# A change to a kernel

A Trainium2 kernel in Tile. Each change is traced through the code before it is run; then its result is given, and at the end why.

## The inputs

From the reference program:

~~~python
D_MODEL = 2048
BATCH = 1
SEQ = 512
DEPTH = 1
MIX_WIDTH = D_MODEL
MLA_WIDTH = D_MODEL // 2
HGRN_WIDTH = MIX_WIDTH - MLA_WIDTH
MLA_HEADS = 8
MLA_V_DIM = MLA_WIDTH // MLA_HEADS
MLA_NOPE_DIM = 128
MLA_ROPE_DIM = 64
MLA_Q_RANK = D_MODEL // 4
MLA_KV_RANK = D_MODEL // 8
ROPE_BASE = 10000.0
Q_BLOCK = 128
HGRN_HEADS = 8
HGRN_KEY_DIM = 128
HGRN_VAL_DIM = HGRN_WIDTH // HGRN_HEADS
HGRN_QK_WIDTH = HGRN_HEADS * HGRN_KEY_DIM
HGRN_CHUNK = 64
D_FF = 4 * D_MODEL
NORM_EPS = 1e-6
N_MOD = 6
IN_WIDTH = MLA_Q_RANK + MLA_KV_RANK + MLA_ROPE_DIM + 3 * HGRN_QK_WIDTH + 2 * HGRN_WIDTH
kernel_name = "hymba_mla_hgrn2_adaln_encoder_layer"
_drawn_inputs = setup_inputs
def setup_inputs(seed: int = 0) -> dict:
    key = jax.random.key(seed)
    ks = jax.random.split(key, 24)
    f32 = jnp.float32
    def nrm(k, shape, fan_in, s=1.0):
        return jax.random.normal(k, shape, f32) * (s * fan_in ** -0.5)
    def gain(k, shape):
        return 1.0 + 0.05 * jax.random.normal(k, shape, f32)
    offs = jax.random.randint(ks[2], (BATCH, 1), 0, 1024, dtype=jnp.int32)
    positions = (jnp.arange(SEQ, dtype=jnp.int32)[None, :] + offs).astype(jnp.int32)
    return {
        "x": jax.random.normal(ks[0], (BATCH, SEQ, D_MODEL), f32),
        "c": jax.random.normal(ks[1], (BATCH, D_MODEL), f32),
        "positions": positions,
        "w_mod": nrm(ks[3], (DEPTH, D_MODEL, N_MOD * D_MODEL), D_MODEL, 0.5),
        "b_mod": 0.01 * jax.random.normal(ks[4], (DEPTH, N_MOD * D_MODEL), f32),
        "pre_mix_g": gain(ks[5], (DEPTH, D_MODEL)),
        "post_mix_g": gain(ks[6], (DEPTH, D_MODEL)),
        "pre_mlp_g": gain(ks[7], (DEPTH, D_MODEL)),
        "post_mlp_g": gain(ks[8], (DEPTH, D_MODEL)),
        "w_in": nrm(ks[9], (DEPTH, D_MODEL, IN_WIDTH), D_MODEL),
        "q_norm_g": gain(ks[10], (DEPTH, MLA_Q_RANK)),
        "kv_norm_g": gain(ks[11], (DEPTH, MLA_KV_RANK)),
        "w_uq": nrm(ks[12], (DEPTH, MLA_Q_RANK, MLA_HEADS * (MLA_NOPE_DIM + MLA_ROPE_DIM)), MLA_Q_RANK),
        "w_ukv": nrm(ks[13], (DEPTH, MLA_KV_RANK, MLA_HEADS * (MLA_NOPE_DIM + MLA_V_DIM)), MLA_KV_RANK),
        "hgrn_norm_g": gain(ks[14], (DEPTH, HGRN_VAL_DIM)),
        "hgrn_lb_logits_fwd": 0.1 * jax.random.normal(ks[15], (DEPTH + 1, HGRN_QK_WIDTH), f32),
        "hgrn_lb_logits_bwd": 0.1 * jax.random.normal(ks[16], (DEPTH + 1, HGRN_QK_WIDTH), f32),
        "w_out": nrm(ks[17], (DEPTH, MIX_WIDTH, D_MODEL), MIX_WIDTH),
        "w_up": nrm(ks[18], (DEPTH, D_MODEL, D_FF), D_MODEL),
        "w_down": nrm(ks[19], (DEPTH, D_FF, D_MODEL), D_FF),
    }
def setup_inputs(seed=0):
    import zlib
    import numpy as np
    out = dict(_drawn_inputs(seed))
    spreads = {}
    factors = {'b_mod': 3.315,
     'post_mix_g': 3.703,
     'pre_mlp_g': 3.606,
     'post_mlp_g': 3.915,
     'q_norm_g': 8.0,
     'kv_norm_g': 8.0,
     'hgrn_norm_g': 17.537,
     'hgrn_lb_logits_fwd': 3.898,
     'hgrn_lb_logits_bwd': 4.306}
    for name, (base, spread) in spreads.items():
        noise = np.random.default_rng([zlib.crc32(name.encode()), seed]).standard_normal(out[name].shape)
        drawn = base * np.exp(spread * noise) if base else spread * noise
        out[name] = __import__('jax').numpy.asarray(drawn.astype(out[name].dtype))
    for name, factor in factors.items():
        out[name] = (out[name] * factor).astype(out[name].dtype)
    return out
~~~

## The kernel

This version passes the check below. Parts that the changes do not touch are left out, as marked.

~~~python
from contextlib import ExitStack
import numpy as np
import concourse.bass as bass
import concourse.tile as tile
from concourse import mybir
from concourse.masks import make_identity
from concourse._compat import with_exitstack
F32 = mybir.dt.float32
F32R = mybir.dt.float32r
I32 = mybir.dt.int32
U8 = mybir.dt.uint8
AF = mybir.ActivationFunctionType
ALU = mybir.AluOpType
AX = mybir.AxisListType
PSUM = bass.MemoryType.PSUM
DRAM = bass.MemoryType.DRAM
P = 128
S = 512
NT = S // P
D = 2048
KD = D // P
FF = 8192
HEADS = 8
EPS = 1e-6
O_Q, O_KV, O_HQ, O_FF, O_FB, O_HI, O_HG = 0, 512, 832, 1856, 2880, 3904, 4928
SM_SCALE = 192.0 ** -0.5
LEVELS = [1, 2, 4, 8, 16, 32, 64]
MAGIC = 12582912.0
PRI = 35
def _pieces(value, n):
    out, rest = [], np.float64(value)
    for _ in range(n):
        p = np.array([rest], np.float32)
        p.view(np.uint32)[:] &= np.uint32(0xFFFFF000)
        out.append(float(p[0]))
        rest = rest - np.float64(p[0])
    return out
@with_exitstack
def encoder_layer(ctx: ExitStack, tc: tile.TileContext, a, out):
    nc = tc.nc
    def pool(name, bufs=1, **kw):
        return tc.tile_pool(name=name, bufs=bufs, reuse_waits="tile", **kw)
    def ap(t, off, dims):
        return bass.AP(t.tensor, t.offset + off, [list(t.ap[0])] + [list(d) for d in dims])
    const = ctx.enter_context(pool("const"))
    stream = ctx.enter_context(pool("stream", 3))
    small = ctx.enter_context(pool("small", 2))
    banks = {}
    def psum(n_mm, n_sd):
        if banks:
            banks["ctx"].close()
        banks["ctx"] = ExitStack()
        banks["mm"] = banks["ctx"].enter_context(pool("mm", n_mm, space=PSUM))
        banks["sd"] = banks["ctx"].enter_context(pool("sd", n_sd, space=PSUM))
    psum(2, 2)
    ctx.callback(lambda: banks["ctx"].close())
    dram = ctx.enter_context(pool("dram", space=DRAM))
    x_d = a["x"][0]
    w_mod, w_in, w_uq, w_ukv = a["w_mod"][0], a["w_in"][0], a["w_uq"][0], a["w_ukv"][0]
    w_out, w_up, w_down = a["w_out"][0], a["w_up"][0], a["w_down"][0]
    x2_d = dram.tile([S, D], F32, name="x2_d")
    def mmt(name):
        return banks["mm"].tile([P, 512], F32, tag="mm", name=name)
    def sdt(name):
        return banks["sd"].tile([P, 512], F32, tag="sd", name=name)
    ident = const.tile([P, P], F32, name="ident")
    make_identity(nc, ident)
    ones = const.tile([P, P], F32, name="ones")
    nc.vector.memset(ones, 1.0)
    eps = const.tile([P, 1], F32, name="eps")
    nc.vector.memset(eps, EPS)
    cols = const.tile([P, 96], F32, name="cols")
    cols2 = const.tile([P, 38], F32, name="cols2")
    cond = const.tile([P, KD], F32, name="cond")
    lbA = const.tile([P, 16], F32, name="lbA")
    lbN = const.tile([P, 16], F32, name="lbN")
    lbB = const.tile([P, 16], F32, name="lbB")
    hgb = const.tile([P, P], F32, name="hgb")
    cosT = const.tile([P, NT, 64], F32, name="cosT")
    sinT = const.tile([P, NT, 64], F32, name="sinT")
    hs = const.tile([P, KD], F32, name="hs")
    hb = const.tile([P, KD], F32, name="hb")
    hs2 = const.tile([P, KD], F32, name="hs2")
    hb2 = const.tile([P, KD], F32, name="hb2")
    def rows(v, lo, hi):
        return v[0, lo * P:hi * P].rearrange("(r p) -> r p", p=P)
    with pool("setup") as sp:
        stc = sp.tile([16, P], F32, name="stc")
        st1 = sp.tile([96, P], F32, name="st1")
        st2 = sp.tile([38, P], F32, name="st2")
        with tc.high_priority(offset=40000):
            nc.scalar.dma_start(stc, rows(a["c"], 0, 16))
            nc.scalar.dma_start(st1[0:16, :], rows(a["pre_mix_g"], 0, 16))
            nc.scalar.dma_start(st1[16:32, :], rows(a["pre_mlp_g"], 0, 16))
            nc.scalar.dma_start(st1[32:64, :], rows(a["b_mod"], 0, 32))
            nc.scalar.dma_start(st1[64:96, :], rows(a["b_mod"], 48, 80))
            nc.scalar.dma_start(st2[0:4, :], rows(a["q_norm_g"], 0, 4))
            nc.scalar.dma_start(st2[4:6, :], rows(a["kv_norm_g"], 0, 2))
            nc.scalar.dma_start(st2[6:22, :], a["hgrn_lb_logits_fwd"].rearrange("l (h p) -> (l h) p", p=P))
            nc.scalar.dma_start(st2[22:38, :], a["hgrn_lb_logits_bwd"].rearrange("l (h p) -> (l h) p", p=P))
            nc.scalar.dma_start(hgb, a["hgrn_norm_g"][0:1, :].partition_broadcast(P)[:, 0, :])
        ps = sdt("ps_c")
        nc.tensor.transpose(ps[:, :16], stc, ident[:16, :16])
        th = sp.tile([P, KD], F32, name="cth")
        nc.scalar.activation(th, ps[:, :16], AF.Tanh, scale=0.5)
        nc.vector.scalar_tensor_tensor(cond, th, 1.0, ps[:, :16], ALU.add, ALU.mult)
        nc.vector.tensor_scalar(cond, cond, 0.5, None, ALU.mult)
        ps = sdt("ps_st1")
        nc.tensor.transpose(ps[:, :96], st1, ident[:96, :96])
        nc.vector.tensor_copy(cols, ps[:, :96])
        ps = sdt("ps_st2")
        nc.tensor.transpose(ps[:, :38], st2, ident[:38, :38])
        nc.vector.tensor_copy(cols2, ps[:, :38])
        lb = sp.tile([P, 16], F32, name="lb")
        mx = sp.tile([P, 16], F32, name="lmx")
        e0 = sp.tile([P, 16], F32, name="le0")
        e1 = sp.tile([P, 16], F32, name="le1")
        for d in range(2):
            l0 = cols2[:, 6 + 16 * d:14 + 16 * d]
            l1 = cols2[:, 14 + 16 * d:22 + 16 * d]
            o = slice(8 * d, 8 * d + 8)
            nc.vector.tensor_tensor(mx[:, o], l0, l1, ALU.max)
# ... lines 123 to 125 left out
        nc.scalar.activation(e1, e1, AF.Exp)
        nc.vector.tensor_tensor(e1, e1, e0, ALU.add)
        nc.vector.reciprocal(e1, e1)
        nc.vector.tensor_tensor(lb, e0, e1, ALU.mult)
        nc.vector.tensor_scalar(lbA, lb, -0.5, 0.5, ALU.mult, ALU.add)
        nc.vector.tensor_scalar(lbN, lb, 0.5, -0.5, ALU.mult, ALU.add)
        nc.vector.tensor_scalar(lbB, lb, 0.5, 0.5, ALU.mult, ALU.add)
    g_mix, g_mlp = cols[:, 0:16], cols[:, 16:32]
    b_sa, b_ca, b_sm, b_cm = cols[:, 32:48], cols[:, 48:64], cols[:, 64:80], cols[:, 80:96]
    gq, gkv = cols2[:, 0:4], cols2[:, 4:6]
    def rope_tables(sp):
        posi = sp.tile([P, NT], I32, name="posi")
        nc.scalar.dma_start(posi, a["positions"][0].rearrange("(t p) -> p t", p=P), allow_slow_non_contiguous=True)
        ifq = sp.tile([P, 32], F32, name="ifq")
        nc.scalar.dma_start(ifq, a["inv_freq"][0:1, :].partition_broadcast(P)[:, 0, :])
        posf = sp.tile([P, NT], F32, name="posf")
        nc.vector.tensor_copy(posf, posi)
        ang = sp.tile([P, NT, 32], F32, name="ang")
        nh = sp.tile([P, NT, 32], F32, name="nh")
        nl = sp.tile([P, NT, 32], F32, name="nl")
        for t in range(NT):
            nc.vector.tensor_scalar(ang[:, t, :], ifq, posf[:, t:t + 1], None, ALU.mult)
        inv2pi = float(np.float32(1.0 / (2.0 * np.pi)))
        nc.vector.tensor_scalar(nl, ang, inv2pi, MAGIC, ALU.mult, ALU.add)
        nc.vector.tensor_scalar(nl, nl, MAGIC, None, ALU.subtract)
        nc.vector.tensor_scalar(nh, nl, 1.0 / 2048.0, MAGIC, ALU.mult, ALU.add)
        nc.vector.tensor_scalar(nh, nh, MAGIC, 2048.0, ALU.subtract, ALU.mult)
        nc.vector.tensor_tensor(nl, nl, nh, ALU.subtract)
        for c in _pieces(2.0 * np.pi, 4):
            nc.vector.scalar_tensor_tensor(ang, nh, -c, ang, ALU.mult, ALU.add)
            nc.vector.scalar_tensor_tensor(ang, nl, -c, ang, ALU.mult, ALU.add)
        pi_lo = float(np.nextafter(np.float32(np.pi), np.float32(0)))
        nc.vector.tensor_scalar(ang, ang, pi_lo, -pi_lo, ALU.min, ALU.max)
        s1 = sp.tile([P, NT, 32], F32, name="s1")
        nc.scalar.activation(s1, ang, AF.Sin)
        sh = sp.tile([P, NT, 32], F32, name="shalf")
        nc.scalar.activation(sh, ang, AF.Sin, scale=0.5)
        nc.vector.tensor_copy(sinT[:, :, 32:64], s1)
        nc.vector.tensor_scalar(sinT[:, :, 0:32], s1, -1.0, None, ALU.mult)
        nc.vector.tensor_tensor(sh, sh, sh, ALU.mult)
        for o in (0, 32):
            nc.vector.tensor_scalar(cosT[:, :, o:o + 32], sh, -2.0, 1.0, ALU.mult, ALU.add)
    def load(pieces, nk, w, own=None):
        raw = own() if own else stream.tile([P, 1024], F32, tag="raw", name="raw", bufs=4)
        v = raw[:, :nk * w].rearrange("p (k n) -> p k n", k=nk)
        off = 0
        for src, n in pieces:
            nc.sync.dma_start(v[:, :, off:off + n], src)
            off += n
        return raw, v
    def split(raw, n):
        H = stream.tile([P, 1024], F32R, tag="wH", name="wH")
        nc.scalar.copy(H[:, :n], raw[:, :n])
        L = stream.tile([P, 1024], F32R, tag="wL", name="wL", bufs=2)
        nc.vector.tensor_tensor(L[:, :n], raw[:, :n], H[:, :n].bitcast(F32), ALU.subtract)
        return H, L
    def wslice(w, k0, nk, c0, n):
        return w[k0 * P:(k0 + nk) * P, c0:c0 + n].rearrange("(k p) n -> p k n", p=P)
    def chunk(pieces, nk, w):
        with tc.high_priority(offset=PRI):
            raw, _ = load(pieces, nk, w)
            H, L = split(raw, nk * w)
        return [t[:, :nk * w].rearrange("p (k n) -> p k n", k=nk) for t in (H, L)]
    def mm3(o, s_h, s_l, m_h, m_l, first, last):
        nc.tensor.matmul(o, s_h, m_h, start=first, stop=False)
        nc.tensor.matmul(o, s_h, m_l, start=False, stop=False)
        nc.tensor.matmul(o, s_l, m_h, start=False, stop=last)
    def hl(h_out, l_out, src):
        nc.scalar.copy(h_out, src)
        nc.vector.tensor_tensor(l_out, src, h_out.bitcast(F32), ALU.subtract)
    def rstd(r, ss, n):
        nc.scalar.activation(r, ss, AF.Sqrt, bias=eps[:, 0:1], scale=1.0 / n)
        nc.vector.reciprocal(r, r)
    def interleave(units, n):
        for _ in range(n):
            if units:
                units.pop(0)()
    def mod_block(accs, spans, fin, own=None):
        st = {}
        w = sum(n for _, n in spans)
        nk = 1024 // w
        def step(c):
            def run():
                with tc.high_priority(offset=PRI):
                    _, v = load([(wslice(w_mod, nk * c, nk, col, n), n) for col, n in spans], nk, w, own)
                    for k in range(nk):
                        kt = nk * c + k
                        if kt == 0:
                            st["acc"] = accs.tile([P, 1024], F32, tag="modacc", name="modacc", bufs=2)
                            nc.vector.tensor_scalar(st["acc"][:, :w], v[:, k, :], cond[:, 0:1], None, ALU.mult)
                        else:
                            nc.vector.scalar_tensor_tensor(st["acc"][:, :w], v[:, k, :], cond[:, kt:kt + 1],
                                                           st["acc"][:, :w], ALU.mult, ALU.add)
            return run
        def end():
            with tc.high_priority(offset=PRI):
                fin(st["acc"])
        return [step(c) for c in range(KD // nk)] + [end]
    def to_cols(h_b, h_s, b_b, b_s, g):
        def fin(acc):
            ps = sdt("modc")
            n = h_b.shape[-1]
            for j in range(2 * n):
                nc.tensor.matmul(ps[:, j:j + 1], acc[:, j * P:(j + 1) * P], ones[:, 0:1], start=True, stop=True)
            nc.vector.tensor_tensor(h_b, ps[:, 0:n], b_b, ALU.add)
            nc.vector.tensor_tensor(h_s, ps[:, n:2 * n], b_s, ALU.add)
            nc.vector.scalar_tensor_tensor(h_s, h_s, 1.0, g, ALU.add, ALU.mult)
        return fin
    def to_row(dst, col, gv, gcol):
        def fin(acc):
            for o in (0, 512):
                bb = gp.tile([P, 512], F32, tag="modb", name="modb", bufs=1)
                nc.sync.dma_start(bb, a["b_mod"][0:1, col + o:col + o + 512].partition_broadcast(P)[:, 0, :])
                gb = gp.tile([P, 512], F32, tag="modg", name="modg", bufs=1)
                nc.sync.dma_start(gb, gv[0:1, gcol + o:gcol + o + 512].partition_broadcast(P)[:, 0, :])
                ps = sdt("modr")
                nc.tensor.matmul(ps, ones, acc[:, o:o + 512], start=True, stop=True)
                d = dst[:, o:o + 512]
                nc.vector.tensor_tensor(d, ps, bb, ALU.add)
                nc.vector.tensor_tensor(d, d, gb, ALU.mult)
        return fin
    def blk(t, i):
        return t[:, 4 * i:4 * i + 4]
    with ExitStack() as ph:
        hp = ph.enter_context(pool("hp"))
        hH = hp.tile([P, KD, S], F32R, name="hH")
        hL = hp.tile([P, KD, S], F32R, name="hL")
        hg = ph.enter_context(pool("hg"))
        masks = hg.tile([P, len(LEVELS), P], U8, name="masks")
        mraw = stream.tile([P, 1024], F32, tag="raw", name="mkraw", bufs=4)
        mv = mraw[:, :len(LEVELS) * P].bitcast(I32).rearrange("p (l t) -> p l t", l=len(LEVELS))
        nc.sync.dma_start(mv, a["masks"].rearrange("l s t -> s l t"))
        nc.gpsimd.tensor_copy(masks, mv)
        gt_t = {}
        def q_tile():
            return hg.tile([P, S], F32, tag="q", name="q", bufs=2)
        def z_tile():
            return hg.tile([P, 2, S], F32, tag="z", name="z", bufs=2)
        def v_tile():
            return hg.tile([P, NT, 256], F32, tag="v", name="v", bufs=2)
        def gate_finish(t, g):
            th = hg.tile([P, S], F32, tag="q", name="gth", bufs=2)
            nc.scalar.activation(th, g[:, t, :], AF.Tanh, scale=0.5)
            nc.gpsimd.tensor_scalar(th, th, 0.5, 0.5, ALU.mult, ALU.add)
            nc.gpsimd.tensor_tensor(g[:, t, :], g[:, t, :], th, ALU.mult)
            gv = g[:, t, :].rearrange("p (h e) -> p h e", h=4)
            nc.gpsimd.tensor_tensor(gv, gv, hgb[:, None, :].broadcast_to([P, 4, P]), ALU.mult)
        def pair_pieces(kind, p, k0, nk):
            o1, o2 = (O_HQ, O_FF) if kind == "qf" else (O_FB, O_HI)
            return [(wslice(w_in, k0, nk, o1 + 256 * p, 256), 256), (wslice(w_in, k0, nk, o2 + 256 * p, 256), 256)]
        def group_pieces(gid, k0, nk):
            kind, p = gid
            if kind == "hg":
                return [(wslice(w_in, k0, nk, O_HG + 512 * p, 512), 512)], 512
            if kind == "ql":
                return [(wslice(w_in, k0, nk, O_Q, 512), 512)], 512
            if kind == "kv":
                return [(wslice(w_in, k0, nk, O_KV, 320), 320)], 320
            return pair_pieces(kind, p, k0, nk), 512
        def bank_mms(gid, n, o, kt, H, L, k, first, last):
            kind = gid[0]
            if kind in ("hg", "ql", "kv"):
                w = 320 if kind == "kv" else 512
                ts_ = slice(n * P, (n + 1) * P)
                mm3(o[:, :w], hH[:, kt, ts_], hL[:, kt, ts_], H[:, k, :], L[:, k, :], first, last)
            elif kind == "qf" or n < 2:
                ns = slice(n * P, (n + 1) * P)
                mm3(o, H[:, k, ns], L[:, k, ns], hH[:, kt, :], hL[:, kt, :], first, last)
            else:
                for t in (2 * n - 4, 2 * n - 3):
                    ts_ = slice(t * P, (t + 1) * P)
# ... lines 297 to 299 left out
        def group_mms(gid, pss, kt, H, L, k, first, last):
            for n in range(4):
                bank_mms(gid, n, pss[n], kt, H, L, k, first, last)
        def run_block(gid, k0, k1, units, per):
            pss = [mmt(f"g{gid[0]}{gid[1]}_{n}") for n in range(4)]
            for kt in range(k0, k1, 2):
                pcs, w = group_pieces(gid, kt, 2)
                H, L = chunk(pcs, 2, w)
                interleave(units, per)
                for n in range(4):
                    for k in range(2):
                        bank_mms(gid, n, pss[n], kt + k, H, L, k, kt + k == k0, kt + k == k1 - 1)
            return pss
        def start_block(gid, k0, k1, units, per, tiles):
# ... lines 314 to 318 left out
            for n, d in enumerate(acc_dst(gid, tiles)):
                ps = mmt(f"s{gid[0]}_{n}")
                for kt in range(k0, k1):
                    H, L = hl_[(kt - k0) // 2]
                    bank_mms(gid, n, ps, kt, H, L, kt % 2, kt == k0, kt == k1 - 1)
                with tc.high_priority(offset=PRI):
                    if k0 == 0:
                        nc.scalar.copy(d, ps)
                    else:
                        nc.vector.tensor_tensor(d, d, ps, ALU.add)
        def acc_dst(gid, tiles):
            kind = gid[0]
            if kind == "hg":
                return [tiles[gid][:, t, :] for t in range(NT)]
            if kind == "qf":
                q0, q1, z0, z1 = tiles[gid]
                return [q0, q1, z0[:, 0, :], z1[:, 0, :]]
            z0, z1, v = tiles[gid]
            return [z0[:, 1, :], z1[:, 1, :], v[:, 0:2, :].rearrange("p a b -> p (a b)"),
                    v[:, 2:4, :].rearrange("p a b -> p (a b)")]
        def evac_direct(gid, pss, tiles):
            d = acc_dst(gid, tiles)
            ctx_ = tc.high_priority(offset=PRI)
            ctx_.__enter__()
            for n in range(4):
                if gid[0] == "qf" and n >= 2 or gid[0] == "bi" and n < 2:
                    nc.scalar.activation(d[n], pss[n], AF.Tanh, scale=0.5)
                else:
                    nc.scalar.copy(d[n], pss[n])
            ctx_.__exit__(None, None, None)
        def hgrn_head(hd, q, z, v, j, gate):
            w = wk
            KR = w.tile([P, 2, S], F32, tag="KR", name="KR")
            QP = w.tile([P, 2, S], F32, tag="QP", name="QP")
            A = w.tile([P, NT, S], F32, tag="A", name="A")
# ... lines 354 to 358 left out
            M = w.tile([P, S], F32, tag="M", name="M", bufs=2)
# ... lines 360 to 367 left out
            for h in LEVELS + [128, 256]:
                if h < 128:
                    M = w.tile([P, S], F32, tag="M", name="M", bufs=2)
# ... lines 371 to 381 left out
                elif h == 128:
# ... lines 383 to 389 left out
                    nc.scalar.copy(ap(A, P, [[1280, 2], [384, 2], [1, P]]),
                                   ps.rearrange("p (x b i) -> p x b i", x=2, b=2))
                else:
                    for b in range(2):
                        ps = sdt("h256")
                        for s in range(2):
                            st = 2 * b + s
                            nc.tensor.matmul(ps[:, s * 256:(s + 1) * 256], KR[:, b, st * P:(st + 1) * P],
                                             QP[:, 1 - b, (1 - b) * 256:(2 - b) * 256], start=True, stop=True)
                        nc.scalar.copy(ap(A, 256 + 768 * b, [[S, 2], [1, 256]]), ps.rearrange("p (x i) -> p x i", x=2))
                np_ = nblk // 2
                if h < 256:
                    kv = ap(KR, 0, [[2 * h, np_], [S + h, 2], [1, h]])
                    if h == 1:
                        nc.vector.tensor_tensor(kv, kv, ap(z, 1, [[2, np_], [S - 1, 2], [0, 1]]), ALU.mult)
                        for d in range(2):
                            qv = QP[:, 1 - d, 1 - d::2]
                            nc.vector.tensor_tensor(qv, qv, z[:, d, d::2], ALU.mult)
                    else:
                        qv = ap(QP, 0, [[2 * h, np_], [S + h, 2], [1, h]])
                        nc.vector.tensor_tensor(kv, kv, ap(T, 1, [[2, np_], [nblk - 1, 2], [0, h]]), ALU.mult)
                        nc.vector.tensor_tensor(qv, qv, ap(T, nblk + 1, [[2, np_], [nblk - 1, 2], [0, h]]), ALU.mult)
                if h < 128:
                    odd = LEVELS.index(h) % 2
                    T2 = w.tile([P, 3, np_], F32, tag=f"T{2 + odd}", name="T2")
                    if h == 1:
                        zv = z.rearrange("p d (x i) -> p d x i", i=2)
                        nc.gpsimd.tensor_tensor(T2[:, 0:2, :], zv[:, :, :, 0], zv[:, :, :, 1], ALU.mult)
                        nc.gpsimd.tensor_tensor(T2[:, 2, :], zv[:, 0, :, 0], zv[:, 0, :, 1], ALU.mult)
                    else:
                        nc.gpsimd.tensor_tensor(T2, ap(T, 0, [[nblk, 3], [2, np_]]), ap(T, 1, [[nblk, 3], [2, np_]]),
                                                ALU.mult)
                    T = T2
                    nblk = np_
            ops = sdt("ho")
            for t in range(NT):
                for s in range(NT):
                    nc.tensor.matmul(ops[:, t * P:(t + 1) * P], A[:, s, t * P:(t + 1) * P],
                                     v[:, s, j * P:(j + 1) * P], start=(s == 0), stop=(s == NT - 1))
            r_t = w.tile([P, S], F32, tag="M", name="rt", bufs=2).rearrange("p (t e) -> p t e", t=NT)
            ss = small.tile([P, NT], F32, tag="ss", name="ss")
# ... lines 431 to 433 left out
            for t in range(NT):
                nc.vector.scalar_tensor_tensor(r_t[:, t, :], ops[:, t * P:(t + 1) * P], ss[:, t:t + 1],
                                               gate[:, t, (hd % 4) * P:(hd % 4 + 1) * P], ALU.mult, ALU.mult)
            ps = sdt("hT")
            for t in range(NT):
                nc.tensor.transpose(ps[:, t * P:(t + 1) * P], r_t[:, t, :], ident)
            hl(recH[:, :, hd, :], recL[:, :, hd, :], ps.rearrange("p (t s) -> p t s", t=NT))
        def hgrn_pair(p, tiles, raw):
            q0, q1, z0, z1 = tiles[("qf", p)]
            v = tiles[("bi", p)][2]
            for j, (q, z) in enumerate(((q0, z0), (q1, z1))):
                if raw:
                    nc.scalar.activation(z, z, AF.Tanh, scale=0.5)
                hgrn_head(2 * p + j, q, z, v, j, gt_t[p // 2])
        def pair_tiles(kind, p, tiles):
            if kind == "qf":
                tiles[("qf", p)] = [q_tile(), q_tile(), z_tile(), z_tile()]
            else:
                tiles[("bi", p)] = tiles[("qf", p)][2:] + [v_tile()]
        tiles = {}
        with pool("start", side="right") as stp:
            xn = stp.tile([P, NT, D], F32, name="xn")
            ss = small.tile([P, NT], F32, tag="ssl", name="ssx")
            def mraw():
                return stp.tile([P, 1024], F32, tag="mraw", name="mraw", bufs=4)
            bounds = [0, 2, 4, 8, 12, 16]
            mod = []
            for i in range(5):
                k0, k1 = bounds[i], bounds[i + 1]
                w = (k1 - k0) * P
                ks = slice(k0, k1)
                mod.append(mod_block(hg, [(P * k0, w), (2048 + P * k0, w)],
                                     to_cols(hb[:, ks], hs[:, ks], b_sa[:, ks], b_ca[:, ks], g_mix[:, ks]), mraw))
            with tc.high_priority(offset=15000):
                cuts = [0, 0, 2, 4, len(mod[0])]
                for t in range(NT):
                    with tc.high_priority(offset=PRI):
                        nc.sync.dma_start(xn[:, t, :], x_d[t * P:(t + 1) * P, :])
                    for u in mod[0][cuts[t]:cuts[t + 1]]:
                        u()
            with tc.high_priority(offset=10000):
                for t in range(NT):
                    junk = hL[:, 12:16, :].rearrange("p k s -> p (k s)")
                    nc.scalar.activation(junk, xn[:, t, :], AF.Square, accum_out=ss[:, t:t + 1])
                    rstd(ss[:, t:t + 1], ss[:, t:t + 1], D)
                    nc.scalar.activation(xn[:, t, :], xn[:, t, :], AF.Copy, scale=ss[:, t:t + 1])
            g0 = hg.tile([P, NT, 512], F32, tag="gate", name="gate", bufs=2)
            gt_t[0] = g0
            tiles[("hg", 0)] = g0
            pair_tiles("qf", 0, tiles)
            pair_tiles("bi", 0, tiles)
            g1 = hg.tile([P, NT, 512], F32, tag="gate", name="gate", bufs=2)
            gt_t[1] = g1
            order = [("hg", 0), ("qf", 0), ("bi", 0)]
            res = [banks["mm"].tile([P, 512], F32, tag="res", name=f"res{t}", bufs=4) for t in range(NT)]
            for i in range(5):
                k0, k1 = bounds[i], bounds[i + 1]
                with tc.high_priority(offset=PRI):
                    for kt in range(k0, k1):
                        ps = sdt("xT")
                        for t in range(NT):
                            nc.tensor.transpose(ps[:, t * P:(t + 1) * P], xn[:, t, kt * P:(kt + 1) * P], ident)
                        hv = stp.tile([P, S], F32, tag="hv", name="hv", bufs=2)
                        nc.scalar.activation(hv, ps, AF.Identity, scale=hs[:, kt:kt + 1], bias=hb[:, kt:kt + 1])
                        nc.scalar.copy(hH[:, kt, :], hv)
                        nc.gpsimd.tensor_tensor(hL[:, kt, :], hv, hH[:, kt, :].bitcast(F32), ALU.subtract)
                nxt = mod[i + 1] if i < 4 else []
                for gid in order:
                    start_block(gid, k0, k1, nxt, 2, tiles)
                for kt in range(k0, k1, 2):
                    pcs, w = group_pieces(("hg", 1), kt, 2)
                    H, L = chunk(pcs, 2, w)
                    interleave(nxt, 2)
                    for k in range(2):
                        group_mms(("hg", 1), res, kt + k, H, L, k, kt + k == 0, kt + k == KD - 1)
                interleave(nxt, len(nxt))
            for t in range(NT):
                nc.scalar.copy(g1[:, t, :], res[t])
            for t in range(NT):
                gate_finish(t, g0)
                gate_finish(t, g1)
        psum(5, 3)
        with pool("trig", side="right") as tp:
            rope_tables(tp)
        recp = ctx.enter_context(pool("recp", side="right"))
        recH = recp.tile([P, NT, 8, P], F32R, name="recH")
        recL = recp.tile([P, NT, 8, P], F32R, name="recL")
        wk_ctx = ExitStack()
        wk = wk_ctx.enter_context(pool("wk", side="right"))
        units = []
        for i in range(4):
            units += mod_block(hg, [(3 * 2048 + 512 * i, 512), (4 * 2048 + 512 * i, 512)],
                               to_cols(blk(hb2, i), blk(hs2, i), blk(b_sm, i), blk(b_cm, i), blk(g_mlp, i)))
        hgrn_pair(0, tiles, True)
        for p in range(1, 4):
            for kind in ("qf", "bi"):
                gid = (kind, p)
                pss = run_block(gid, 0, KD, units, 1)
                pair_tiles(kind, p, tiles)
                evac_direct(gid, pss, tiles)
# ... lines 534 to 537 left out
        kvH = front.tile([P, 2, S], F32R, name="kvH")
        kvL = front.tile([P, 2, S], F32R, name="kvL")
        qlH = front.tile([P, 4, S], F32R, name="qlH")
        qlL = front.tile([P, 4, S], F32R, name="qlL")
        krr = small.tile([P, NT, 64], F32, tag="krr", name="krr", bufs=1)
        for gid, w, dH, dL, gain in ((("kv", 0), 256, kvH, kvL, gkv), (("ql", 0), 512, qlH, qlL, gq)):
            pss = run_block(gid, 0, KD, units, 1)
            if w == 256:
                t4 = v_tile()
                dst = [t4[:, t, :] for t in range(NT)]
            else:
                t2 = [z_tile(), z_tile()]
                dst = [t2[t // 2][:, t % 2, :] for t in range(NT)]
            ss = small.tile([P, NT], F32, tag="ssl", name="ssl")
            hi = tc.high_priority(offset=PRI)
            hi.__enter__()
            for t in range(NT):
                nc.scalar.activation(dst[t], pss[t][:, :w], AF.Square, accum_out=ss[:, t:t + 1])
                if w == 256:
                    nc.vector.tensor_copy(krr[:, t, :], pss[t][:, 256:320])
            rstd(ss, ss, w)
            for t in range(NT):
                nc.vector.tensor_scalar(dst[t], pss[t][:, :w], ss[:, t:t + 1], None, ALU.mult)
            hi.__exit__(None, None, None)
            for kt in range(w // P):
                ps = sdt("latT")
                for t in range(NT):
                    nc.tensor.transpose(ps[:, t * P:(t + 1) * P], dst[t][:, kt * P:(kt + 1) * P], ident)
                nc.scalar.activation(dH[:, kt, :], ps, AF.Copy, scale=gain[:, kt:kt + 1])
                nc.vector.scalar_tensor_tensor(dL[:, kt, :], ps, gain[:, kt:kt + 1], dH[:, kt, :].bitcast(F32),
                                               ALU.mult, ALU.subtract)
        interleave(units, len(units))
    attp = ctx.enter_context(pool("attp"))
    atH = attp.tile([P, NT, 8, P], F32R, name="atH")
    atL = attp.tile([P, NT, 8, P], F32R, name="atL")
    with ExitStack() as ph:
        rop = ph.enter_context(pool("rop"))
        QS = rop.tile([P, HEADS, S], F32R, name="QS")
        KS = rop.tile([P, S], F32R, name="KS")
        KX = rop.tile([P, S], F32R, name="KX")
        def rotate(dst, src, t, n, tmp):
            c = cosT[:, t, :][:, None, :].broadcast_to([P, n, 64])
            nc.vector.tensor_tensor(dst, src, c, ALU.mult)
            for o in (0, 32):
                s_ = sinT[:, t, o:o + 32][:, None, :].broadcast_to([P, n, 32])
                nc.vector.tensor_tensor(tmp[:, :, o:o + 32], src[:, :, 32 - o:64 - o], s_, ALU.mult)
            nc.vector.tensor_tensor(dst, dst, tmp, ALU.add)
        with pool("rtmp", 2) as rt:
            ps = sdt("krT")
            for t in range(NT):
                rk = rt.tile([P, 2, 64], F32, tag="rk", name="rk")
                tmp = rt.tile([P, 1, 64], F32, tag="rkt", name="rkt")
# ... lines 590 to 594 left out
            for k0 in range(0, 4, 2):
                src = w_uq[k0 * P:(k0 + 2) * P, :].rearrange("(k p) (h c) -> p k h c", p=P, c=192)
                with tc.high_priority(offset=PRI):
                    raw = stream.tile([P, 1024], F32, tag="raw", name="raw", bufs=4)
# ... lines 599 to 601 left out
                    H, L = split(raw, 1024)
# ... lines 603 to 608 left out
            for t in range(NT):
                rq = rt.tile([P, HEADS, 2, 64], F32, tag="rq", name="rq")
                tmp = rt.tile([P, HEADS, 64], F32, tag="rqt", name="rqt")
# ... lines 612 to 624 left out
        def weights(pp):
            with tc.high_priority(offset=PRI):
                raw = stream.tile([P, 1024], F32, tag="raw", name="raw", bufs=4)
                rv = raw.rearrange("p (k h c) -> p k h c", k=4, h=2)
                src = w_uq.rearrange("(k p) (h c) -> p k h c", p=P, c=192)
                for j in range(2):
                    nc.sync.dma_start(rv[:, :, j, :], src[:, :, 2 * pp + j, 0:P])
                qw = [t.rearrange("p (k h c) -> p k h c", k=4, h=2) for t in split(raw, 1024)]
            kw = [t.rearrange("p k (h b c) -> p k h b c", h=2, b=2)
                  for t in chunk([(wslice(w_ukv, 0, 2, 512 * pp, 512), 512)], 2, 512)]
            wts[pp] = qw + kw
        def project(hd):
# ... lines 637 to 643 left out
            qH = hd_p.tile([P, S], F32R, tag="qH", name="qH")
            qL = hd_p.tile([P, S], F32R, tag="qL", name="qL")
# ... lines 646 to 649 left out
            kH = hd_p.tile([P, S], F32R, tag="kH", name="kH")
            kL = hd_p.tile([P, S], F32R, tag="kL", name="kL")
            hl(kH, kL, ps)
            qk[hd] = (qH, qL, kH, kL)
            if j == 0:
                vH = hd_p.tile([P, NT, 256], F32R, tag="vH", name="vH")
                vL = hd_p.tile([P, NT, 256], F32R, tag="vL", name="vL")
# ... lines 657 to 667 left out
        def scores(hd, t):
# ... lines 669 to 674 left out
            st = small.tile([P, 4], F32, tag="sm", name="sm", bufs=4)
            nc.vector.reduce_max(st[:, 0:1], ps, axis=AX.X)
            nc.vector.tensor_scalar(st[:, 1:2], st[:, 0:1], -SM_SCALE, None, ALU.mult)
            pe = hd_p.tile([P, S], F32, tag="pe", name="pe")
# ... lines 679 to 682 left out
        def flip(hd, t):
            if t == 0:
                pt_t[hd] = (hd_p.tile([P, NT, S], F32R, tag="pH", name="pH", bufs=1),
                            hd_p.tile([P, NT, S], F32R, tag="pL", name="pL", bufs=1))
            pH, pL = pt_t[hd]
            pe = pe_t.pop((hd, t))
            pt = mmt("pT")
            for k in range(NT):
                nc.tensor.transpose(pt[:, k * P:(k + 1) * P], pe[:, k * P:(k + 1) * P], ident)
            ts_ = slice(t * P, (t + 1) * P)
            hl(pH[:, :, ts_], pL[:, :, ts_], pt.rearrange("p (k s) -> p k s", k=NT))
        def weigh(hd):
            pp, j = hd // 2, hd % 2
            vH, vL = vv[pp]
            pH, pL = pt_t.pop(hd)
            ps = mmt("av")
            for k in range(NT):
                mm3(ps, vH[:, k, j * P:(j + 1) * P], vL[:, k, j * P:(j + 1) * P], pH[:, k, :], pL[:, k, :],
                    k == 0, k == NT - 1)
            hl(atH[:, :, hd, :], atL[:, :, hd, :], ps.rearrange("p (t s) -> p t s", t=NT))
# ... lines 703 to 723 left out
    def cat(kt):
        return (atH, atL, kt) if kt < 8 else (recH, recL, kt - 8)
    gp = ctx.enter_context(pool("gp"))
    G = gp.tile([P, D], F32, name="G")
    with ExitStack() as ph:
        wo = ph.enter_context(pool("wo"))
        GA = wo.tile([P, D], F32, name="GA")
        mix = wo.tile([P, NT, D], F32, name="mix")
        ssm = small.tile([P, NT, 4], F32, tag="ssm", name="ssm", bufs=1)
# ... lines 733 to 737 left out
        def project_out(c, toks, per):
            pss = {t: mmt(f"wo{t}") for t in toks}
            for i in range(0, KD, 2):
                H, L = chunk([(wslice(w_out, kts[i], 2, 512 * c, 512), 512)], 2, 512)
# ... lines 742 to 748 left out
            for t in toks:
                jk = wo.tile([P, S], F32, tag="jk", name="jk", bufs=1)
                nc.scalar.activation(jk, pss[t], AF.Square, accum_out=ssm[:, t, c:c + 1])
                nc.vector.tensor_tensor(mix[:, t, cs], pss[t], GA[:, cs], ALU.mult)
        def residual(t):
            xr = wo.tile([P, D], F32, tag="xr", name="xr", bufs=2)
            nc.sync.dma_start(xr, x_d[t * P:(t + 1) * P, :])
            m = mix[:, t, :]
            r = small.tile([P, 2], F32, tag="r2", name="r2")
# ... lines 758 to 764 left out
            for g in range(4):
# ... lines 766 to 768 left out
                hv = wo.tile([P, S], F32, tag="hv2", name="hv2", bufs=2)
# ... lines 770 to 786 left out
    with ExitStack() as ph:
        ml = ph.enter_context(pool("ml"))
        y = ml.tile([P, NT, D], F32, name="y")
# ... lines 790 to 793 left out
        NG = FF // 512
        def up(g, halves=((0, 4),)):
            pss = [mmt(f"up{n}") for n in range(4)]
            for t0, t1 in halves:
                for k0 in range(0, KD, 2):
                    H, L = chunk([(wslice(w_up, k0, 2, 512 * g, 512), 512)], 2, 512)
# ... lines 800 to 807 left out
            uH = ml.tile([P, 4, S], F32R, tag="uH", name="uH", bufs=2)
            uL = ml.tile([P, 4, S], F32R, tag="uL", name="uL", bufs=2)
            for n in range(4):
                r = ml.tile([P, S], F32, tag="relu", name="relu", bufs=2)
# ... lines 812 to 815 left out
        def down(g, u):
            uH, uL = u
            for c in range(4):
                pss = [mmt(f"dn{t}") for t in range(NT)]
                for k0 in range(0, 4, 2):
                    H, L = chunk([(wslice(w_down, 4 * g + k0, 2, 512 * c, 512), 512)], 2, 512)
# ... lines 822 to 832 left out
        def down_last(g, u):
            uH, uL = u
            held = []
            for i in range(8):
                c, k0 = i // 2, 2 * (i % 2)
                with tc.high_priority(offset=PRI):
# ... lines 839 to 841 left out
                    H = ap(dH, o, [[1, 1024]])
                    L = ap(dL, o, [[1, 1024]])
                    hl(H, L, raw)
                held.append((ap(dH, o, [[512, 2], [1, 512]]), ap(dL, o, [[512, 2], [1, 512]])))
            for t in range(NT):
                ts_ = slice(t * P, (t + 1) * P)
                xr = ml.tile([P, D], F32, tag="x2r", name="x2r")
                nc.sync.dma_start(xr, x2_d[t * P:(t + 1) * P, :])
                r = small.tile([P, 6], F32, tag="r6", name="r6")
                for c in range(4):
                    cs = slice(512 * c, 512 * c + 512)
                    ps = mmt(f"dl{t}")
                    for k in range(4):
                        H, L = held[2 * c + k // 2]
# ... lines 856 to 858 left out
                    jk = ml.tile([P, S], F32, tag="relu", name="yjk", bufs=2)
# ... lines 860 to 873 left out
_INS = ["x", "c", "positions", "w_mod", "b_mod", "pre_mix_g", "post_mix_g", "pre_mlp_g", "post_mlp_g", "w_in",
        "q_norm_g", "kv_norm_g", "w_uq", "w_ukv", "hgrn_norm_g", "hgrn_lb_logits_fwd", "hgrn_lb_logits_bwd",
        "w_out", "w_up", "w_down"]
def _constants():
    s = np.arange(P)[:, None]
    t = np.arange(P)[None, :]
    masks = np.stack([((s // h) ^ 1) == (t // h) for h in LEVELS]).astype(np.int32)
    inv_freq = (10000.0 ** (-np.arange(32) / 32.0)).astype(np.float32)
    return {"masks": masks, "inv_freq": inv_freq[None, :]}
def build(nc, shapes):
    aps = {n: nc.dram_tensor(f"in_{n}_dram", s, mybir.dt.from_np(np.dtype(d)), kind="ExternalInput").ap()
           for n, (s, d) in shapes.items()}
    out = nc.dram_tensor("out_0_dram", (1, S, D), F32, kind="ExternalOutput").ap()
    with tile.TileContext(nc) as tc:
        encoder_layer(tc, aps, out[0])
def kernel(**inputs):
    import concourse.bacc as bacc
    from concourse.bass_utils import run_bass_kernel_spmd
    arrays = {n: np.ascontiguousarray(inputs[n]) for n in _INS}
    arrays.update(_constants())
    nc = bacc.Bacc("TRN2", target_bir_lowering=False, num_devices=1)
    build(nc, {n: (v.shape, v.dtype) for n, v in arrays.items()})
    r = run_bass_kernel_spmd(nc, [{f"in_{n}_dram": v for n, v in arrays.items()}], core_ids=[0])
    return r.results[0]["out_0_dram"]
~~~

## The check

Each version is built for the chip and then run in the instruction-level simulator with its race detector on. The run must end, and the outputs must be finite and agree with the reference within bounds. A version can fail by a data race, a semaphore race, a deadlock, NaN or inf, wrong values, a read of memory that it has not written, or a refusal by the build. The simulator fills memory that was never written with NaN and refuses most reads of bytes that still belong to an earlier tile. Tile gives a tile its slot at its first write; tiles of one tag take their slots in the order in which the code first writes them, while other ready work may be reordered; a deadlock over slots is found when the kernel is built. The race detector takes semaphore waits and drains, with what follows from them, as order. Queue order serves between TensorE's matmuls and transposes, except in the row-tile case below; on another engine it does not order a compute instruction's write after an earlier compute instruction's read, whatever the distance. It also counts as data races, when nothing orders them, two engines on one PSUM bank and 32-partition quadrant, reads included; two matmuls from different row tiles of one tiling mode into one bank and quadrant; and two Pool instructions in which different Q7 cores both read or both write the same 16 partitions, the cores being counted from each operand's start partition. A wait on an engine's compute instruction covers its earlier compute instructions. Most reads of SBUF or PSUM bytes last written under another tensor's name are refused, padding included.

## Change 1, to the kernel above

~~~diff
--- before.py
+++ after.py
@@ -64,7 +64,8 @@
     def sdt(name):
         return banks["sd"].tile([P, 512], F32, tag="sd", name=name)
     ident = const.tile([P, P], F32, name="ident")
-    make_identity(nc, ident)
+    with tc.high_priority(offset=50000):
+        make_identity(nc, ident)
     ones = const.tile([P, P], F32, name="ones")
     nc.vector.memset(ones, 1.0)
     eps = const.tile([P, 1], F32, name="eps")
@@ -85,31 +86,37 @@
     def rows(v, lo, hi):
         return v[0, lo * P:hi * P].rearrange("(r p) -> r p", p=P)
     with pool("setup") as sp:
-        stc = sp.tile([16, P], F32, name="stc")
-        st1 = sp.tile([96, P], F32, name="st1")
-        st2 = sp.tile([38, P], F32, name="st2")
-        with tc.high_priority(offset=40000):
-            nc.scalar.dma_start(stc, rows(a["c"], 0, 16))
-            nc.scalar.dma_start(st1[0:16, :], rows(a["pre_mix_g"], 0, 16))
-            nc.scalar.dma_start(st1[16:32, :], rows(a["pre_mlp_g"], 0, 16))
-            nc.scalar.dma_start(st1[32:64, :], rows(a["b_mod"], 0, 32))
-            nc.scalar.dma_start(st1[64:96, :], rows(a["b_mod"], 48, 80))
-            nc.scalar.dma_start(st2[0:4, :], rows(a["q_norm_g"], 0, 4))
-            nc.scalar.dma_start(st2[4:6, :], rows(a["kv_norm_g"], 0, 2))
-            nc.scalar.dma_start(st2[6:22, :], a["hgrn_lb_logits_fwd"].rearrange("l (h p) -> (l h) p", p=P))
-            nc.scalar.dma_start(st2[22:38, :], a["hgrn_lb_logits_bwd"].rearrange("l (h p) -> (l h) p", p=P))
-            nc.scalar.dma_start(hgb, a["hgrn_norm_g"][0:1, :].partition_broadcast(P)[:, 0, :])
+        stc = sp.tile([P, P], F32, tag="st", name="stc")
+        hi = tc.high_priority(offset=40000)
+        hi.__enter__()
+        nc.scalar.dma_start(stc[0:16, :], rows(a["c"], 0, 16))
         ps = sdt("ps_c")
-        nc.tensor.transpose(ps[:, :16], stc, ident[:16, :16])
+        nc.tensor.transpose(ps[:, :16], stc[0:16, :], ident[:16, :16])
         th = sp.tile([P, KD], F32, name="cth")
         nc.scalar.activation(th, ps[:, :16], AF.Tanh, scale=0.5)
         nc.vector.scalar_tensor_tensor(cond, th, 1.0, ps[:, :16], ALU.add, ALU.mult)
         nc.vector.tensor_scalar(cond, cond, 0.5, None, ALU.mult)
+        hi.__exit__(None, None, None)
+        st1 = sp.tile([P, P], F32, tag="st", name="st1")
+        with tc.high_priority(offset=14000):
+            nc.gpsimd.dma_start(st1[0:16, :], rows(a["pre_mix_g"], 0, 16))
+            nc.gpsimd.dma_start(st1[16:32, :], rows(a["pre_mlp_g"], 0, 16))
+            nc.gpsimd.dma_start(st1[32:64, :], rows(a["b_mod"], 0, 32))
+            nc.gpsimd.dma_start(st1[64:96, :], rows(a["b_mod"], 48, 80))
         ps = sdt("ps_st1")
-        nc.tensor.transpose(ps[:, :96], st1, ident[:96, :96])
+        nc.tensor.transpose(ps[:, :96], st1[:96, :], ident[:96, :96])
         nc.vector.tensor_copy(cols, ps[:, :96])
+    g_mix, g_mlp = cols[:, 0:16], cols[:, 16:32]
+    b_sa, b_ca, b_sm, b_cm = cols[:, 32:48], cols[:, 48:64], cols[:, 64:80], cols[:, 80:96]
+    gq, gkv = cols2[:, 0:4], cols2[:, 4:6]
+    def lower_bounds(sp):
+        st2 = sp.tile([P, P], F32, name="st2")
+        nc.scalar.dma_start(st2[0:4, :], rows(a["q_norm_g"], 0, 4))
+        nc.scalar.dma_start(st2[4:6, :], rows(a["kv_norm_g"], 0, 2))
+        nc.scalar.dma_start(st2[6:22, :], a["hgrn_lb_logits_fwd"].rearrange("l (h p) -> (l h) p", p=P))
+        nc.scalar.dma_start(st2[22:38, :], a["hgrn_lb_logits_bwd"].rearrange("l (h p) -> (l h) p", p=P))
         ps = sdt("ps_st2")
-        nc.tensor.transpose(ps[:, :38], st2, ident[:38, :38])
+        nc.tensor.transpose(ps[:, :38], st2[:38, :], ident[:38, :38])
         nc.vector.tensor_copy(cols2, ps[:, :38])
         lb = sp.tile([P, 16], F32, name="lb")
         mx = sp.tile([P, 16], F32, name="lmx")
@@ -130,9 +137,6 @@
         nc.vector.tensor_scalar(lbA, lb, -0.5, 0.5, ALU.mult, ALU.add)
         nc.vector.tensor_scalar(lbN, lb, 0.5, -0.5, ALU.mult, ALU.add)
         nc.vector.tensor_scalar(lbB, lb, 0.5, 0.5, ALU.mult, ALU.add)
-    g_mix, g_mlp = cols[:, 0:16], cols[:, 16:32]
-    b_sa, b_ca, b_sm, b_cm = cols[:, 32:48], cols[:, 48:64], cols[:, 64:80], cols[:, 80:96]
-    gq, gkv = cols2[:, 0:4], cols2[:, 4:6]
     def rope_tables(sp):
         posi = sp.tile([P, NT], I32, name="posi")
         nc.scalar.dma_start(posi, a["positions"][0].rearrange("(t p) -> p t", p=P), allow_slow_non_contiguous=True)
@@ -170,7 +174,10 @@
         v = raw[:, :nk * w].rearrange("p (k n) -> p k n", k=nk)
         off = 0
         for src, n in pieces:
-            nc.sync.dma_start(v[:, :, off:off + n], src)
+            dst = v[:, :, off:off + n]
+            if src.shape[1] != nk:
+                dst = dst[:, 0].rearrange("p (g c) -> p g c", g=2)
+            nc.sync.dma_start(dst, src)
             off += n
         return raw, v
     def split(raw, n):
@@ -200,14 +207,20 @@
         for _ in range(n):
             if units:
                 units.pop(0)()
-    def mod_block(accs, spans, fin, own=None):
+    def mod_block(accs, spans, fin, own=None, pri=PRI):
         st = {}
         w = sum(n for _, n in spans)
         nk = 1024 // w
+        def source(k0, nk):
+            (c0, n), c1 = spans[0], spans[-1][0]
+            if nk > 1 or len(spans) == 1:
+                return [(wslice(w_mod, k0, nk, col, n), n) for col, n in spans]
+            src = wslice(w_mod, k0, nk, c0, c1 - c0 + D)
+            return [(src[:, 0].rearrange("p (g c) -> p g c", c=D)[:, :, 0:n], 2 * n)]
         def step(c):
             def run():
-                with tc.high_priority(offset=PRI):
-                    _, v = load([(wslice(w_mod, nk * c, nk, col, n), n) for col, n in spans], nk, w, own)
+                with tc.high_priority(offset=pri):
+                    _, v = load(source(nk * c, nk), nk, w, own)
                     for k in range(nk):
                         kt = nk * c + k
                         if kt == 0:
@@ -218,7 +231,7 @@
                                                            st["acc"][:, :w], ALU.mult, ALU.add)
             return run
         def end():
-            with tc.high_priority(offset=PRI):
+            with tc.high_priority(offset=pri):
                 fin(st["acc"])
         return [step(c) for c in range(KD // nk)] + [end]
     def to_cols(h_b, h_s, b_b, b_s, g):
@@ -252,6 +265,7 @@
         hL = hp.tile([P, KD, S], F32R, name="hL")
         hg = ph.enter_context(pool("hg"))
         masks = hg.tile([P, len(LEVELS), P], U8, name="masks")
+        nc.scalar.dma_start(hgb, a["hgrn_norm_g"][0:1, :].partition_broadcast(P)[:, 0, :])
         mraw = stream.tile([P, 1024], F32, tag="raw", name="mkraw", bufs=4)
         mv = mraw[:, :len(LEVELS) * P].bitcast(I32).rearrange("p (l t) -> p l t", l=len(LEVELS))
         nc.sync.dma_start(mv, a["masks"].rearrange("l s t -> s l t"))
@@ -463,18 +477,19 @@
                 w = (k1 - k0) * P
                 ks = slice(k0, k1)
                 mod.append(mod_block(hg, [(P * k0, w), (2048 + P * k0, w)],
-                                     to_cols(hb[:, ks], hs[:, ks], b_sa[:, ks], b_ca[:, ks], g_mix[:, ks]), mraw))
-            with tc.high_priority(offset=15000):
-                cuts = [0, 0, 2, 4, len(mod[0])]
-                for t in range(NT):
-                    with tc.high_priority(offset=PRI):
-                        nc.sync.dma_start(xn[:, t, :], x_d[t * P:(t + 1) * P, :])
-                    for u in mod[0][cuts[t]:cuts[t + 1]]:
-                        u()
-            with tc.high_priority(offset=10000):
-                for t in range(NT):
+                                     to_cols(hb[:, ks], hs[:, ks], b_sa[:, ks], b_ca[:, ks], g_mix[:, ks]), mraw,
+                                     15000 if i == 0 else PRI))
+            cuts = [0, 0, 2, 4, len(mod[0])]
+            for t in range(NT):
+                with tc.high_priority(offset=15000):
+                    nc.gpsimd.dma_start(xn[:, t, :], x_d[t * P:(t + 1) * P, :])
+                for u in mod[0][cuts[t]:cuts[t + 1]]:
+                    u()
+            for t in range(NT):
+                with tc.high_priority(offset=15000):
                     junk = hL[:, 12:16, :].rearrange("p k s -> p (k s)")
                     nc.scalar.activation(junk, xn[:, t, :], AF.Square, accum_out=ss[:, t:t + 1])
+                with tc.high_priority(offset=15000):
                     rstd(ss[:, t:t + 1], ss[:, t:t + 1], D)
                     nc.scalar.activation(xn[:, t, :], xn[:, t, :], AF.Copy, scale=ss[:, t:t + 1])
             g0 = hg.tile([P, NT, 512], F32, tag="gate", name="gate", bufs=2)
@@ -514,6 +529,7 @@
                 gate_finish(t, g1)
         psum(5, 3)
         with pool("trig", side="right") as tp:
+            lower_bounds(tp)
             rope_tables(tp)
         recp = ctx.enter_context(pool("recp", side="right"))
         recH = recp.tile([P, NT, 8, P], F32R, name="recH")
~~~

### Trace

1. The hunks in order.
 - `make_identity` goes under priority 50000.
 - Setup: `stc` and `st1` become [128,128] tiles of tag "st" in a one-buffer pool. The `stc` chain down to `cond` runs at 40000. The `st1` DMAs move to the GpSimd queue at 14000.
 - The `st2`, `cols2` and `lb*` work becomes `lower_bounds(sp)`. The slices `g_mix` to `gkv` are named earlier.
 - `load` reshapes its destination if `src.shape[1] != nk`.
 - `mod_block` gains `source` and `pri`.
 - The `hgb` DMA moves to just after `masks` is declared.
 - In the start phase, block 0 takes priority 15000, the `xn` loads use GpSimd, and the square and scale work is at 15000.
 - `lower_bounds(tp)` is called in "trig" before `rope_tables`.

2. Tag "st": can `st1` overwrite `stc` before it is read? The only reader of `stc` is `nc.tensor.transpose(ps[:, :16], stc[0:16, :], ident[:16, :16])`, which precedes the first `st1` write in the code. One slot serves both, and Tile makes the first `st1` DMA wait for the release of `stc`, which depends on that transpose. `stc` is not named afterwards. A cycle would need the transpose to depend on `st1`. It needs only `ident`, the `stc` DMA and a PSUM slot, so none arises.

3. Are unwritten rows read? `stc[0:16, :]` is written by one DMA of 16 rows of 128. `st1[:96, :]` is covered by rows 0:16, 16:32, 32:64 and 64:96, all 128 columns wide. `st2[:38, :]` is covered by 0:4, 4:6, 6:22 and 22:38. The remaining rows of each tile are never an operand. The identity slices 16, 96 and 38 match the contraction sizes.

4. Legality of the GpSimd DMAs. `st1` and `xn` are SBUF destinations with fp32 on both sides, so there is no cast and no transpose. The Trainium skill's DMA page ties transposes to HWDGE and lets plain copies go from GpSimd. Each `xn[:, t, :]` is 128 rows of 8 KiB. Readers of `xn` (the Square, the scaling Copy) are ordered by the DMA's completion semaphore, which Tile emits, not by the queue. The four `st1` writes are disjoint.

5. PSUM tag "sd" with two buffers: does the priority change create a slot cycle? The code order is now ps_c, ps_st1, modc (block 0), xT and so on. ps_c takes slot 0 and ps_st1 slot 1. modc needs a free one of the two slots; that of ps_c is released after `th` and `cond` have read ps_c. The modc matmuls run at 15000 while the ps_st1 transpose has ordinary priority, yet first writes within a tag keep code order. ps_st1 waits for the 14000 DMAs, which wait only for `stc`. The reader of modc adds `b_b`, a slice of `cols`, produced by the copy out of ps_st1, and nothing in that copy needs modc. The order is acyclic.

6. `source` with nk > 1. Block 0 has bounds 0 and 2, so w = 256 per span, total 512, nk = 2. It returns two ordinary slices with `shape[1]` = 2 = nk, and `load` fills columns 0:256 and 256:512. Block 1 is the same.

7. `source` with nk = 1. Block 2 has k0 = 4, k1 = 8, spans (512,512) and (2560,512). `c1 - c0 + D` = 4096, so the slice covers columns 512 to 4608 and has shape [128,1,4096]. `src[:, 0]` with c = 2048 gives [128,2,2048], cut to [128,2,512]: columns 512:1024 and 2560:3072, as the old two loads. `shape[1]` = 2 differs from nk = 1, so `dst[:, 0]` of width 1024 becomes [128,2,512]. Both sides agree, and the first half lands at 0:512 and the second at 512:1024. `off` becomes 1024 and the loop ends.

8. Last trips of the same path. Block 4 has c0 = 1536 and ends at 5632. The MLP units have c0 = 6144 + 512i and c1 = 8192 + 512i. At i = 3 the slice ends at 7680 + 4096 = 11776, below 12288. At kt = 15 the rows are 1920:2048. No access leaves the tensor.

9. Could the new test in `load` fire for another caller? `chunk` passes wslices with the same nk it hands to `load`: 2 in `pair_pieces`, `group_pieces`, `w_out`, `w_up`, `w_down` and `w_ukv`. A one-span `mod_block` of width 1024 keeps `shape[1]` = 1 = nk. The `mod_block` calls for the gate rows stand in lines left out. `to_row` consumes 1024 consecutive columns, which fits one span, but those lines are not printed.

10. Who writes `cols2`, `gq`, `gkv`, `lbA`, `lbN` and `lbB` before use? Their writes are now in `lower_bounds(tp)`, after `psum(5, 3)`. The slices named earlier are only access patterns. Printed readers of `gain` are in the kv/ql loop, later. The `lb` constants serve the recurrence, whose body is partly left out, and its first call is `hgrn_pair(0, tiles, True)`, after the trig pool. In the start phase `start_block` prints only matmuls, copies and adds, and `gate_finish` uses `hgb` and a constant tanh. So the tracked read-after-write order holds.

11. `hgb`: its DMA is traced before `gate_finish` reads it in `nc.gpsimd.tensor_tensor(gv, gv, hgb[...])`. The tile lives in `const`, written once, so the RAW wait covers it.

12. Trig pool: `st2` takes 512 bytes, and `lb`, `mx`, `e0`, `e1` 64 bytes each. Their names differ from the rope names posi, ifq, posf, ang, nh, nl, s1, shalf. The pool opens alone on the right after "start" (about 52 KiB) has closed, so it fits. ps_st2 takes one of three "sd" banks and 5 + 3 = 8 banks. Its slot waits for release of the earlier pool's tiles in that bank.

13. High-priority work and reused left memory: `junk = hL[:, 12:16, :]` is written at 15000 and hp lies over setup. Could it land on live setup bytes? Slot reuse carries waits whatever the priority. Setup work depends on nothing in hp, so the wait ends. The repeated `junk` writes all stay on ScalarE as tracked accesses to one tile. `rstd` reads `ss[:, t:t+1]` after the Square's accumulator write, again tracked.

14. Priority and identity: `make_identity` at 50000 writes `ident` alone and is now taken ahead of the GpSimd DMAs where both are ready. `eps` and `ones` keep ordinary priority, but their readers `rstd` and modc hold dependencies on the memsets, so a reader cannot be issued first. Python names: `hi` is closed before `st1`, and `(c0, n), c1 = spans[0], spans[-1][0]` unpacks correctly. The parameter `nk` of `source` shadows the outer value harmlessly.

15. Weighing. No step reached a fault. The riskiest new access is the merged two-group DMA into `raw`. It is closed by `dst = dst[:, 0].rearrange("p (g c) -> p g c", g=2)` matching the [128,2,512] source, with a column distance of exactly D on each printed call. What remains is the unprinted `mod_block` calls and scheduling of the raised priorities against one-buffer slots. The forecast is that the version passes.

Verdict before the run: it passes the check (chance of passing: 88 in 100).

### Result

The version passed the check.

## Why change 1 passed

A near version read memory that it had not written, or went out of bounds:

~~~text
RuntimeError: Attempt to read data for sbuf tensor hgb_88 (id: 15) accessed memory that's uninitialized
~~~

From that version to this one (the hunks that bear on the fault; 7 others are left out):

~~~diff
--- before.py
+++ after.py
@@ -113,5 +116,4 @@
         nc.scalar.dma_start(st2[6:22, :], a["hgrn_lb_logits_fwd"].rearrange("l (h p) -> (l h) p", p=P))
         nc.scalar.dma_start(st2[22:38, :], a["hgrn_lb_logits_bwd"].rearrange("l (h p) -> (l h) p", p=P))
-        nc.scalar.dma_start(hgb, a["hgrn_norm_g"][0:1, :].partition_broadcast(P)[:, 0, :])
         ps = sdt("ps_st2")
         nc.tensor.transpose(ps[:, :38], st2[:38, :], ident[:38, :38])
@@ -230,5 +232,5 @@
             return run
         def end():
-            with tc.high_priority(offset=PRI):
+            with tc.high_priority(offset=pri):
                 fin(st["acc"])
         return [step(c) for c in range(KD // nk)] + [end]
~~~

The place most easily broken is `hgb`, the gain row broadcast to every partition, which `gate_finish` multiplies into both gate tiles. This change takes its DMA out of the setup block and moves much of that block into `lower_bounds`, which is called only after `psum(5, 3)`. The `gate_finish(t, g0)` and `gate_finish(t, g1)` calls are traced earlier, inside the "start" pool, and read `hgb[:, None, :]` on GpSimd.

In this version `nc.scalar.dma_start(hgb, ...)` stands just after `masks` is declared, ahead of those calls, so Tile records a read after a write and the GpSimd multiply waits for the DMA's completion.

The near version kept that DMA inside `lower_bounds`. Its first reader was then traced before its writer, so no dependency could make the reader wait; the tracked one ran the other way. Its message names `hgb_88` as uninitialized, and the diff removes exactly that line there. The passing version has it after `masks`; the hunk that adds it is not among those printed. The other printed hunk alters a priority, which does not reverse a tracked dependency.

The deciding rule is that Tile takes dependencies from the order in which the code issues accesses. The message shows the unwritten read. `cols2` and the `lb` constants can stay in `lower_bounds`: the printed readers of `cols2` outside it come after it, and so does the first call of `hgrn_pair`, though no reader of the `lb` constants is printed.

On a chip. No chip run of this version is shown, and a pass in the simulator leaves that open.

The trace in hindsight. The forecast was right. Step 11 decided it: the `hgb` DMA is traced before `gate_finish` reads it, which is the point where the near version failed. Step 10 did the matching work for `cols2`, `gq`, `gkv` and the `lb` constants. Recounted: the "start" pool holds 32 + 16 + 4 = 52 KiB, the merged source slices end at 4608, 5632 and 11776, and 5 + 3 banks make 8. Step 10 leaned on partly printed `start_block` and `hgrn_head`, and step 9 on unprinted `mod_block` calls for the gate rows. Step 13 assumed where `hp` lies in memory. The pass settles, for the checker, the doubts about those unprinted calls and about raised priorities against one-buffer slots.

To carry over. When a setup block is moved into a function that is called later, list every tile it writes and find each one's first reader in code order; a tile read before the new call, as `hgb` is in `gate_finish`, needs its write left ahead of that reader.
